# A change to a kernel

A Trainium2 kernel in raw Bass. Each change is traced through the code before it is run; then its result is given, and at the end why.

## The inputs

From the reference program:

~~~python
D_MODEL = 1024
BATCH = 1
SEQ = 256
DEPTH = 2
HEAD_DIM = 64
ROPE_THETA = 10000.0
A_Q_HEADS = 8
A_KV_HEADS = 2
A_WINDOW = 128
A_BLOCK = 128
B_Q_HEADS = 8
B_Q_RANK = 256
B_IDX_HEADS = 8
B_IDX_DIM = HEAD_DIM
B_TOPK_MAX = 256
B_QBLOCK = 128
C_HEADS = 16
C_BLOCK = 256
C_TOPK = 3
C_QCHUNK = 16
D_FF = 4 * D_MODEL
N_EVEN = (DEPTH + 1) // 2
N_ODD = DEPTH // 2
DN_ALPHA = (2 * DEPTH) ** 0.25
DN_BETA = (8 * DEPTH) ** -0.25
LN_EPS = 1e-5
RMS_EPS = 1e-6
AB_WIDTHS = (A_Q_HEADS * HEAD_DIM, A_KV_HEADS * HEAD_DIM, A_KV_HEADS * HEAD_DIM,
             B_Q_RANK, HEAD_DIM, HEAD_DIM, B_IDX_DIM, B_IDX_HEADS)
AB_IN_WIDTH = sum(AB_WIDTHS)
AB_MIX_WIDTH = (A_Q_HEADS + B_Q_HEADS) * HEAD_DIM
C_WIDTH = C_HEADS * HEAD_DIM
N_A_LAYERS = DEPTH // 2
N_B_LAYERS = DEPTH - N_A_LAYERS
HGRN_EXPAND = 128
HGRN_HEADS = D_MODEL // HGRN_EXPAND
HGRN_DK = HGRN_EXPAND
HGRN_DV = D_MODEL // HGRN_HEADS
HGRN_CHUNK = 64
MLA_HEADS = 16
MLA_NOPE = 128
MLA_ROPE = 64
MLA_V = 128
def setup_inputs(seed=0):
    out = dict(first_inputs(seed))
    for name, value in second_inputs(seed + 1).items():
        if name != "x":
            out[name + "_2"] = value
    return out
def setup_inputs(seed=0):
    import zlib
    import numpy as np
    out = dict(_drawn_inputs(seed))
    spreads = {}
    factors = {'ab_q_norm': 8.0,
     'ab_sinks': 6.295,
     'hgrn_norm_2': 3.351,
     'hgrn_g_norm_2': 4.693,
     'mla_norm_2': 8.0,
     'mla_q_norm_2': 8.0,
     'kv_in_norm_2': 8.0,
     'kv_norm_2': 8.0,
     'final_norm_2': 8.807,
     'mlp_norm_2': 4.258}
    for name, (base, spread) in spreads.items():
        noise = np.random.default_rng([zlib.crc32(name.encode()), seed]).standard_normal(out[name].shape)
        drawn = base * np.exp(spread * noise) if base else spread * noise
        out[name] = __import__('jax').numpy.asarray(drawn.astype(out[name].dtype))
    for name, factor in factors.items():
        out[name] = (out[name] * factor).astype(out[name].dtype)
    return out
~~~

## The kernel

This version passes the check below. Parts that the changes do not touch are left out, as marked.

~~~python
import math
import concourse.bass as bass
from concourse import mybir
from contextlib import ExitStack
D = 1024
SEQ = 256
P = 128
TT = SEQ // P
KT = D // P
HD = 64
D_FF = 4 * D
HEADS_A, KV_A, HEADS_B, HEADS_C = 8, 2, 8, 16
TOPK = min(256, SEQ // 4)
IDX_HEADS = 8
HG_HEADS = 8
# ... lines 16 to 23 left out
AB = 0
M0 = AB + 11
CU = M0 + 32
M1 = CU + 16
HG = M1 + 32
M2 = HG + 20
ML = M2 + 32
M3 = ML + 18
UNITS = M3 + 32
PAIRS = D_FF // 256
COL = {}
# ... lines 35 to 56 left out
ADAW = HTF + 2048
ADAC = ADAW + 3 * D
# ... lines 59 to 64 stand in the diff
    return A[:, at:at + 2 * D]
def two_block_kernel(nc, stream, ada_w, ada_b, x, x_t, pos, cols, ln_g, ln_b, sinks, g_norm, final_norm,
# ... lines 67 to 72 left out
    with ctx:
        def sb(name, shape, dt=f32):
            return ctx.enter_context(nc.sbuf_tensor(name, shape, dt))
        def sem(name):
            return ctx.enter_context(nc.semaphore(name))
# ... lines 78 to 84 left out
        A = sb("A", [P, ARENA])
        ident = sb("ident", [P, P])
        perm = sb("perm", [P, P])
        ones = sb("ones", [P, P])
# ... lines 89 to 94 left out
        silu_c = sb("silu_c", [P, KT])
# ... lines 96 to 112 left out
        B = [banks[:, i, :] for i in range(8)]
        def arena(at, *shape):
            n = 1
            for s in shape:
                n *= s
            v = A[:, at:at + n]
            if len(shape) == 2:
                v = v.rearrange("p (a b) -> p a b", a=shape[0])
            return v
        def two(v):
            return v.rearrange("p (a b) -> p a b", a=2)
        hTf = arena(HTF, KT, SEQ)
        cT_f = arena(HTF + 1024, 2, SEQ)
        ada_acc, gate_r = arena(ADAC, 3 * D), arena(GATE, D)
        ANGLES = SCR + 6 * D
        START_CONSTS = HTF + 3 * 512
        gate_bufs = [((0, 2), X[:, :, :].rearrange("p t d -> p (t d)")), ((2, 5), arena(ADAW, 3 * D)),
                     ((5, 7), arena(SCR + 2 * D, 2 * D)), ((7, 8), arena(HTF, D))]
        gate_w = [buf[:, D * i:D * i + D] for (k0, k1), buf in gate_bufs for i in range(k1 - k0)]
# ... lines 132 to 138 stand in the diff
        R_hi, R_lo = R[:, 0], R[:, 1]
        u_hi = [R[:, 0, 2 * i:2 * i + 2, :] for i in range(2)]
        u_lo = [R[:, 1, 2 * i:2 * i + 2, :] for i in range(2)]
        AB_QK = SCR
        AB_TOK = SCR + 16 * 256
# ... lines 144 to 150 left out
        C_V, C_QK = SCR, SCR + 2048
        C_TMP = C_QK + 4096
        H_Q, H_K, H_F, H_V, H_G, H_ST = 0, 2048, 4096, 6144, 8192, 10240
# ... lines 154 to 157 left out
        L_QN, L_KN, L_QR, L_KR, L_V = 2048, 6144, 10240, 12288, 12544
# ... lines 159 to 165 left out
        m8, iw = arena(AB_MASK + 192, 2, 8), arena(AB_MASK + 208, TT, IDX_HEADS)
# ... lines 167 to 169 left out
        raw_full = [sem(f"raw_full{i}") for i in range(SLOTS)]
        ld_start = [sem(f"ld_start{i}") for i in range(START_BUFS)]
        (hi_done, lo_done, unit_done, fill_done, fill_read, u_ready, v_step, y_done, y_read, rstd_ready,
# ... lines 173 to 178 stand in the diff
            "ld_fn"))
        (consts_ready, c_exp, ang_ready, trig_done, ada_used, gate_used, acc_zero, pool_zero, ada_col, col_ready, gate_ps, gate_read, turn_f,
         turn_ps, roped, s_done, max_done, exp_done, t_done, pt_done, pv_done, o_done) = map(sem, (
            "consts_ready", "c_exp", "ang_ready", "trig_done", "ada_used", "gate_used", "acc_zero", "pool_zero", "ada_col", "col_ready", "gate_ps",
            "gate_read", "turn_f", "turn_ps", "roped", "s_done", "max_done", "exp_done", "t_done", "pt_done", "pv_done",
            "o_done"))
        (ix_ps, ix_relu, ix_used, chosen, e_done, silu_done, lb_in, lb_exp, lv_ps, lv_used, s01_done, ho_ps, ho_sq, ho_read, sq_done, half_ready, staged, o_ready,
         out_ready, stored, duo_scores, duo_max, duo_exp, duo_diag, duo_turned, duo_probs, duo_out, duo_hi, duo_ready) = map(sem, (
# ... lines 187 to 191 left out
        def duo(g):
            buf = [A[:, HTF + 768 * (g % 2) + 384 * e:][:, 0:384] for e in range(2)]
            if g < 8:
# ... lines 195 to 197 left out
                q, k, mask, units = ((g, 4 + kv, "band", (AB + 1, AB + 2, AB + 5 + kv)) if g < 4 else
# ... lines 199 to 204 left out
            return dict(q=q, k=k, v=v, p=buf, diag=[q, k], mask="causal", units=(CU + j, CU + 4 + 2 * j, CU + 5 + 2 * j),
                        bank=0 if c == 6 else 4, to=[t_[:, c, :] for t_ in (R_hi, R_lo)])
        def head(n):
            pp = A[:, HTF + 384 * (n % 2):][:, 0:384], A[:, HTF + 768 + 384 * (n % 2):][:, 0:384]
            return dict(qk=[(tile_at(L_QN, n), tile_at(L_KN, n), 0, NOPE),
                            (tile_at(L_QR, n // 2), tile_at(L_KR, 0), 64 * (n % 2), ROPE)],
                        v=[A[:, L_V + 2 * D * t + 128 * n:][:, 0:128] for t in range(TT)], o=tile_at(L_QN, n), pp=pp,
                        units=(ML + 1, ML + 4) + ((ML + 3, ML + 5, ML + 6) if n < 8 else (ML + 7, ML + 8, ML + 9)))
        O_TILES = {"hg": [tile_at(H_F, j) for j in range(8)],
                   "la": [tile_at(L_QN, j) for j in range(8)], "lb": [tile_at(L_QN, 8 + j) for j in range(8)]}
        STAGE = {"hg": (HTF, HTF + 512), "la": (TURNED, TURNED), "lb": (HTF, HTF + 512)}
# ... lines 216 to 218 left out
        def fills(u, form, src, reader, dsts):
# ... lines 220 to 226 stand in the diff
            return [("rest", u)]
        def downs(u0, groups, after=None):
            s, n_ = [], len(groups)
            for j, g in enumerate(groups):
                if j < n_ - 2:
                    s += [("down", u0 + j, g, j == 0)] + (after or {}).get(j, []) + rest(u0 + j + SLOTS)
            return s + [("last", u0 + n_ - 2, groups[-2:])]
        def ab_steps():
# ... lines 235 to 242 left out
            s += rope(4) + [("gate_sum", 4, 2)] + rest(AB + 5)
# ... lines 244 to 250 stand in the diff
            s += fills(AB + 5, "T", "h", "rope", [AB_TMP]) + some(2) + rope(10)
            s += [("index", h) for h in range(3)] + rest(AB + 8)
            s += fills(AB + 6, "T", "h", "rope", [AB_TMP]) + some(2) + rope(0)
            s += [("index", h) for h in range(3, IDX_HEADS)] + rope(2) + rest(AB + 9)
            for i in range(8 + DUO_LAG):
                s += [("duo", i, 0, 8)]
                if i < TOPK // 16:
# ... lines 258 to 264 stand in the diff
            return s + downs(AB + 7, [0, 1, 2, 3], {0: whole(1, 6), 1: whole(1, 7)})
        def c_steps():
            s = []
            for j in range(4):
                s += fills(CU + j, "N", "h", "plain", [arena(C_V, TT, D)[:, :, 256 * j:256 * j + 256]])
# ... lines 270 to 304 left out
        def mla_steps():
# ... lines 306 to 322 left out
            s += fills(ML + 6, "T", "cq", "plain", [A[:, L_QN + 512 * i:][:, 0:512] for i in range(4)]) + rest(ML + 10)
            late = fills(ML + 7, "T", "ckv", "plain", [A[:, L_KN + 2048 + 512 * i:][:, 0:512] for i in range(4)])
            late += values(ML + 8, 1)
            late += fills(ML + 9, "T", "cq", "plain", [A[:, L_QN + 2048 + 512 * i:][:, 0:512] for i in range(4)])
            for n in range(MLA_HEADS + LAG):
                s += [("head", n)]
                take = 2 if n % 2 else 1
                s, late = s + late[:take], late[take:]
                if n in (3, 6, 8):
                    s += rest({3: ML + 11, 6: ML + 12, 8: ML + 13}[n])
                if n in (11, 13, 15, 17):
                    s += turn_pair("la", (n - 11) // 2)
            assert not late
            return s + downs(ML + 10, list(range(8)), {0: turn_pair("lb", 0) + turn_pair("lb", 1),
                                                       1: turn_pair("lb", 2) + turn_pair("lb", 3)})
        own = lambda name, at=0: (vec[:, COL[name] + at:COL[name] + at + KT], zero8)
        mod = (sc_c, bi_c)
        def bound(b, what, last_unit, sb_, second=None, lead=()):
# ... lines 341 to 354 stand in the diff
        def D_unit(u0, k):
            return u0 + (2 * k + 2 if k < PAIRS - 1 else 2 * PAIRS - 1)
# ... lines 357 to 359 left out
        def _(sp):
            def load(u, s):
                sp.dma_start(raw[:, s, :], stream[u]).then_inc(raw_full[s], 16)
            def load_start(k):
                if k >= START_BUFS:
                    sp.wait_ge(ada_used, adas_before(0, k - START_BUFS + 1))
                sp.dma_start(START_BUF(A, k), ada_w[0, k, :, 0:2 * D]).then_inc(ld_start[k % START_BUFS], 16)
# ... lines 367 to 382 left out
            for (k0, k1), buf in gate_bufs[:-1]:
                sp.dma_start(buf.rearrange("p (k n) -> p k n", n=D),
                             ada_w[0, k0:k1, :, 2 * D:3 * D].rearrange("k p n -> p k n")).then_inc(ld_gate, 16)
# ... lines 386 to 401 left out
        def _(pe):
            n = dict(fill=0, rope=0, turn=0, plain=0, e=0, pair=0, c=0, gates=0, y=0, norm=0, half=0, f=4, staged=0)
            held = {}
# ... lines 405 to 407 left out
            def claim(b):
                if b in held:
                    pe.wait_ge(*held[b])
# ... lines 411 to 420 left out
            def fill(u, part, parts, form, src, reader):
# ... lines 422 to 426 left out
                if u not in led:
# ... lines 428 to 430 left out
                    if u and src != "R":
                        pe.wait_ge(pair_ready, made[src])
# ... lines 433 to 439 left out
                    else:
                        for a in range(1 if form == "Th" else 2):
                            o = bank[:, 256 * a:256 * a + 256]
                            for k in range(kts):
# ... lines 444 to 447 left out
                                if form == "N":
                                    at = P * a
                                    last = mm3(o, hh[:, k, at:at + P], hl[:, k, at:at + P], wh[:, k, 0:256],
                                               wl[:, k, 0:256], k == 0, k == kts - 1)
                                else:
                                    at = 256 * part + P * a
# ... lines 454 to 461 left out
            def lead(units):
                for t in range(TT):
                    if t == 1:
                        groups(1)
                    for i, u in enumerate(units):
# ... lines 467 to 471 left out
                        for k in range(KT):
                            if i == 0 and k % 4 == 0:
                                pe.wait_ge(pair_ready, n["pair"] - 1 + k // 4)
                            at = P * t
# ... lines 476 to 594 left out
            def pv(k):
# ... lines 596 to 599 left out
                pt = h["pp"][1]
                pe.matmul(B[7][:, 0:P], pt[:, 0:P], h["v"][0], start=True, stop=True, skip_group_check=True)
# ... lines 602 to 608 stand in the diff
                        claim((f0 + kp) % 2)
                    else:
                        pe.wait_ge(fill_read, k + (p0 - 1))
                    pe.wait_ge(lo_done, u + 1)
                    wh = w_hi[:, s, :].rearrange("p (k n) -> p k n", k=KT)
                    wl = w_lo[:, s, :].rearrange("p (k n) -> p k n", k=KT)
                    for a in range(2):
                        for kt in range(KT):
                            if isinstance(k, int) and k == 0 and a == 0 and kt % 4 == 0:
                                pe.wait_ge(pair_ready, n["pair"] - 1 + kt // 4)
                            last = mm3(B[(f0 + kp) % 2][:, 256 * a:256 * a + 256],
                                       wh[:, kt, P * a:P * a + P], wl[:, kt, P * a:P * a + P],
                                       hT_hi[:, kt, :], hT_lo[:, kt, :], kt == 0, kt == KT - 1)
                    last.then_inc(unit_done, 1)
                def dn(k, kp, u, s, first=False):
                    pe.wait_ge(lo_done, u + 1)
                    pe.wait_ge(u_ready, PAIRS * m + k + 1)
                    down(u, s, u_hi[kp], u_lo[kp], first)
                for k in range(2):
                    up(k, k, T_unit(u0, k), T_unit(u0, k) % SLOTS)
                pe.wait_ge(y_read, n["y"])
                pe.wait_ge(gate_read, n["gates"])
                dn(0, 0, D_unit(u0, 0), D_unit(u0, 0) % SLOTS, first=True)
                with pe.Fori(0, LOOPS) as i:
                    for j in range(2):
                        ut, ud = T_unit(u0, 2 + j), D_unit(u0, 1 + j)
                        up(2 * i + (2 + j), j, 4 * i + ut, ut % SLOTS)
                        dn(2 * i + (1 + j), (1 + j) % 2, 4 * i + ud, ud % SLOTS)
                k = PAIRS - 2
                up(k, k % 2, T_unit(u0, k), T_unit(u0, k) % SLOTS)
# ... lines 639 to 644 stand in the diff
                          lambda: pe.wait_ge(u_ready, PAIRS * m + k + 1))
                n["fill"] += PAIRS
                n["plain"] += PAIRS
                for j in range(2):
                    held[(f0 + j) % 2] = (fill_read, n["plain"] - 1 + j)
            def gate(first=False):
                if n["y"]:
                    pe.wait_ge(y_read, n["y"] - 2)
                if first:
                    pe.wait_ge(gate_used, KT)
                acc = gate_r if first else ada_acc[:, 2 * D:3 * D]
                for h in range(2):
                    m = pe.matmul(B[4 + h][:, :], ones[:, :], acc[:, 512 * h:512 * h + 512], start=True, stop=True)
                m.then_inc(gate_ps, 1)
                n["gates"] += 1
            pe.wait_ge(consts_ready, 1)
            for step in STEPS:
# ... lines 662 to 664 left out
                elif kind == "finish":
                    pe.wait_ge(ada_used, adas_before(a[0], KT))
                    claim(3)
                    for j in range(2 * KT):
# ... lines 669 to 675 stand in the diff
                elif kind == "rope":
                    pe.wait_ge(turn_f, n["turn"] + 1)
# ... lines 678 to 681 left out
                    held[2] = (roped, n["turn"])
# ... lines 683 to 691 left out
                elif kind == "index":
                    h = a[0]
                    if h == 0:
                        pe.wait_ge(*ready[(AB + 3, 0)])
                        pe.wait_ge(*ready[(AB + 4, 1)])
                        pe.wait_ge(gate_read, n["gates"])
# ... lines 698 to 706 left out
                elif kind == "duo":
                    g, first, last = a
                    if g == first:
                        pe.wait_ge(gate_read, n["gates"])
                        if n["y"]:
                            pe.wait_ge(y_read, n["y"])
# ... lines 713 to 722 left out
                elif kind == "head":
                    k = a[0]
                    if k == 0:
                        pe.wait_ge(y_read, n["y"])
# ... lines 727 to 739 left out
                elif kind in ("down", "last"):
                    u, g = a[0], a[1]
                    if kind == "down" and a[2]:
                        if n["y"]:
                            pe.wait_ge(y_read, n["y"])
                        pe.wait_ge(gate_read, n["gates"])
# ... lines 746 to 761 left out
                        down_last(u, [rows_of(g_) for g_ in g], lambda: None)
# ... lines 763 to 768 stand in the diff
                            n["half"] += 1
# ... lines 770 to 782 stand in the diff
                        if l == 0:
                            pe.wait_ge(silu_done, 8)
                            if g == 0 and n["y"]:
                                pe.wait_ge(y_read, n["y"])
# ... lines 787 to 798 left out
                elif kind == "hg_out":
                    t = a[0]
                    if t == 0:
                        pe.wait_ge(lv_used, 2 * LEVELS)
                        pe.wait_ge(*ready[(HG + 11, 0)])
# ... lines 804 to 824 left out
        def _(act):
# ... lines 826 to 831 left out
            def ahead(u, i=0):
# ... lines 833 to 835 left out
                hi(4 * i + v if not isinstance(i, int) else v, v % SLOTS, i + (v // SLOTS + 1))
            def turned(b, j, scale, bias):
# ... lines 838 to 840 left out
                for i in range(4):
                    k = 4 * (j % 2) + i
                    ins = act.activation(hTf[:, k, P * t:P * t + P], B[b][:, P * i:P * i + P], ACT.Identity,
                                         scale=scale[:, k:k + 1], bias=bias[:, k:k + 1])
                ins.then_inc(pair_f, 1)
            def normalise(t, rms):
                n["rstd"] += 1
                act.wait_ge(rstd_ready, n["rstd"])
                bias = zero8[:, 0:1] if rms else nmr[:, t:t + 1]
                c = slice(512 * t, D)
                act.activation(N[:, t, c], X[:, t, c], ACT.Identity, scale=rstd[:, t:t + 1], bias=bias).then_inc(n_ready, 1)
            def load_ada(s, k, part, i=0):
                act.wait_ge(ada_used, adas_before(s, k - 1, part + 1) if isinstance(i, int) else
# ... lines 854 to 869 stand in the diff
                    if not (isinstance(k, int) and PAIRS * m + k < 2):
                        act.wait_ge(u_ready, k + (PAIRS * m - 1))
                    act.activation(u_f[:, kp, :], B[(f0 + kp) % 2][:, :], ACT.Relu).then_inc(fill_read, 1)
                relu(0, 0, T_unit(u0, 0))
                ahead(T_unit(u0, 0))
                relu(1, 1, T_unit(u0, 1))
                ahead(T_unit(u0, 1))
# ... lines 877 to 899 stand in the diff
            act.wait_ge(acc_zero, 1)
            act.dma_start(ada_acc[0:1, 0:2 * D], ada_b[0:1, 0:2 * D]).then_inc(ld_bias, 16)
            act.wait_ge(acc_zero, 2)
            act.dma_start(gate_r[0:1, :], ada_b[0:1, 2 * D:3 * D]).then_inc(ld_gate, 16)
# ... lines 904 to 906 left out
            for step in STEPS:
                kind, a = step[0], step[1:]
                if kind == "finish" and a[0] == 0:
                    act.wait_ge(ld_xt, 16)
                    act.wait_ge(col_ready, 1)
                    for j in range(4):
                        for k in (2 * j, 2 * j + 1):
                            ins = act.activation(hTf[:, k, :], hTf[:, k, :], ACT.Identity, scale=sc_c[:, k:k + 1],
                                                 bias=bi_c[:, k:k + 1])
# ... lines 916 to 919 left out
                    act.dma_start(buf, ada_w[0, k0, :, 2 * D:3 * D]).then_inc(ld_gate, 16)
                elif kind == "angles":
                    act.wait_ge(ang_ready, 1)
                    for i, dst in enumerate((sinT, cosT)):
# ... lines 924 to 936 stand in the diff
                        ada_begin(1)
                elif kind == "begin":
                    ada_begin(a[0])
                elif kind == "fill":
                    u, part, parts, form, src, reader, dst = a
# ... lines 942 to 948 left out
                    if u == ML + 5 and part == 0:
# ... lines 950 to 1043 left out
                elif kind == "turn":
# ... lines 1045 to 1052 left out
                    at = STAGE[name][j % 2]
                    act.activation(A[:, at:at + 512], B[j][:, :], ACT.Copy).then_inc(pair_f, 1)
                elif kind == "rows":
# ... lines 1056 to 1062 left out
                    act.dma_start(rows[:, 0, :], ln_g[layer, j].partition_broadcast(P)).then_inc(ld_row, 16)
                    act.dma_start(rows[:, 1, :], ln_b[layer, j].partition_broadcast(P)).then_inc(ld_row, 16)
                elif kind == "final_row":
                    act.wait_ge(pair_turned, n["pair"] - 4)
                    act.dma_start(rows[:, 0, :], final_norm.partition_broadcast(P)).then_inc(ld_fn, 16)
                elif kind == "down":
                    ahead(a[0])
                elif kind == "bound":
                    b, what, last_unit, scales, second, _ = a
                    rms = b >= 4
                    act.wait_ge(pair_ready, n["pair"])
                    def square(t):
                        if what == "lnrms":
                            act.wait_ge(x_ready, TT * n["x"] + t + 1)
                        for h in range(2):
                            if what != "lnrms":
                                act.wait_ge(y_read, 4 * b + 2 * t + h + 1)
# ... lines 1080 to 1082 left out
                    if what == "lnrms":
# ... lines 1084 to 1086 left out
                        rms = True
                    for t in range(TT):
                        if b >= 4 and t == 0:
                            square(t)
                        normalise(t, rms)
# ... lines 1092 to 1101 left out
                            ahead(last_unit - 1 + t)
                    SECOND = second
# ... lines 1104 to 1110 stand in the diff
                    act.dma_start(gn_r, g_norm.partition_broadcast(P)).then_inc(ld_gn, 16)
                    act.dma_start(cosT[:, :], rope_2[:, 0, :]).then_inc(ld_rope2, 16)
# ... lines 1113 to 1139 left out
        def _(v):
# ... lines 1141 to 1198 left out
            def ada(s, k, part):
                c = slice(D * part, D * part + D)
# ... lines 1201 to 1207 stand in the diff
                    v.wait_ge(ada_used, adas_before(s, k - 1, part + 1))
# ... lines 1209 to 1216 stand in the diff
                    v.wait_ge(v_step, step + 1)
                    if u_free is not None:
                        v.wait_ge(unit_done, u_free + 1)
                    v.tensor_copy(u_hi[kp], two(u_f[:, kp, :])).then_inc(v_step, 1)
                    v.wait_ge(v_step, step + 2)
# ... lines 1222 to 1227 stand in the diff
                    zero_acc()
# ... lines 1229 to 1234 stand in the diff
                        low_ahead(T_unit(u0, 2 + j), i)
# ... lines 1236 to 1247 stand in the diff
                    st += 2
                    if s_ada:
                        for part in range(3):
                            ada(s_ada, KT - PAIRS + k, part)
                    if T_unit(u0, k) + SLOTS < UNITS:
                        low_ahead(T_unit(u0, k))
                    if k < PAIRS - 1 and D_unit(u0, k - 1) + SLOTS < UNITS:
                        low_ahead(D_unit(u0, k - 1))
                n["step"], n["plain"] = st, p0 + PAIRS
# ... lines 1257 to 1260 left out
            link(v.memset(ones[:, :], 1.0))
            v.wait_ge(c_exp, 1)
            link(v.tensor_scalar(tmp_c[:, 0, :], silu_c[:, :], 1.0, None, ALU.add))
            link(v.reciprocal(tmp_c[:, 1, :], tmp_c[:, 0, :]))
            link(v.tensor_tensor(silu_c[:, :], tmp_c[:, 1, :], vec[:, 0:KT], ALU.mult))
# ... lines 1266 to 1271 left out
            v.memset(gate_r, 0.0).then_inc(acc_zero, 1)
# ... lines 1273 to 1296 left out
            def finish(s):
# ... lines 1298 to 1302 left out
                else:
# ... lines 1304 to 1308 left out
                    v.tensor_tensor(bi_c[:, :], tmp_c[:, 1, :], shift, ALU.add).then_inc(col_ready, 1)
            for step in STEPS:
# ... lines 1311 to 1321 left out
                elif kind == "gate_sum":
                    v.wait_ge(ld_gate, 16 * (len(gate_bufs) + 1))
                    for i, k in enumerate(a[1:]):
                        v.scalar_tensor_tensor(out=gate_r, in0=gate_w[k], scalar=silu_c[:, k:k + 1], in1=gate_r,
# ... lines 1326 to 1334 stand in the diff
                    n["plain"] += reader == "plain"
                    if reader == "plain":
                        n["u"][u] = n["plain"]
                    if reader in ("silu", "forget", "gate"):
# ... lines 1339 to 1342 left out
                        if reader == "silu":
                            v.scalar_tensor_tensor(out=dst, in0=e, scalar=1.0, in1=dst, op0=ALU.add,
                                                   op1=ALU.mult).then_inc(silu_done, 1)
                        elif reader == "gate":
                            link(v.scalar_tensor_tensor(out=dst, in0=two(e), scalar=1.0, in1=dst, op0=ALU.add,
# ... lines 1348 to 1353 left out
                        else:
# ... lines 1355 to 1359 left out
                            v.tensor_scalar(k, f, -1.0, 1.0, ALU.mult, ALU.add).then_inc(silu_done, 1)
                elif kind == "rope":
# ... lines 1362 to 1379 left out
                    v.tensor_tensor(d, d, tb, ALU.add).then_inc(roped, 1)
# ... lines 1381 to 1435 left out
                elif kind == "duo":
# ... lines 1437 to 1449 left out
                    if g < last:
                        b, at = 2 * (g % 2), duo(g)["bank"]
# ... lines 1452 to 1483 left out
                elif kind == "turn":
                    name, j = a
                    at, c = STAGE[name][j % 2], slice(2 * j, 2 * j + 2)
                    split(two(A[:, at:at + 512]), *(t_[:, c, :] for t_ in TURN_TO[name]))
                elif kind == "bound":
                    b, what, last_unit, _, second, lead = a
                    if b == 0:
                        v.wait_ge(ld_x, 16)
                    def residual(t, halves=(0, 1)):
                        for h in halves:
                            if (t, h) == (1, 1):
                                v.wait_ge(unit_done, last_unit + 1)
# ... lines 1496 to 1498 left out
                            if b < 4:
                                ins = v.tensor_tensor(N[:, t, c], y[:, :], gate_r[:, c], ALU.mult)
                            else:
                                ins = v.tensor_tensor(X[:, t, c], y[:, :], X[:, t, c], ALU.add)
                            ins.then_inc(y_read, 1)
                            n["y"] += 1
                            v.wait_ge(y_read, n["y"])
                            if b < 4:
                                link(v.scalar_tensor_tensor(out=X[:, t, c], in0=X[:, t, c], scalar=ALPHA, in1=N[:, t, c],
                                                            op0=ALU.mult, op1=ALU.add))
                            if b < 4 or t == 1:
                                (link if h else mark)(v.bn_stats(bn[:, t, h, :], X[:, t, c]))
                    def half(rms):
# ... lines 1512 to 1531 left out
                    def affine(t):
# ... lines 1533 to 1536 left out
                        v.tensor_tensor(X[:, t, :], X[:, t, :], rows[:, 1, :], ALU.add).then_inc(x_ready, 1)
# ... lines 1538 to 1566 left out
                    for t in range(TT if what != "lnrms" else 0):
# ... lines 1568 to 1578 left out
                        if t == 1 and what in ("ln", "rms") and not lead:
                            split_tile(0, hT_hi, hT_lo)
                    if what == "final":
                        v.wait_ge(half_ready, n["half"])
                        v.wait_ge(ld_fn, 16)
                        for t in range(TT):
                            normalised()
                            v.tensor_tensor(N[:, t, :], N[:, t, :], rows[:, 0, :], ALU.mult).then_inc(out_ready, 1)
# ... lines 1587 to 1594 left out
                        n["n"] += TT
                    if what != "final":
# ... lines 1597 to 1603 stand in the diff
                    l0, l1 = vec[:, COL["lb"]:COL["lb"] + KT], vec[:, COL["lb"] + KT:COL["lb"] + 2 * KT]
                    link(v.tensor_tensor(tmp_c[:, 2, :], l0, l1, ALU.max))
# ... lines 1606 to 1608 left out
                    link(v.tensor_tensor(tmp_c[:, 0, :], tmp_c[:, 2, :], tmp_c[:, 3, :], ALU.add))
                    link(v.reciprocal(tmp_c[:, 1, :], tmp_c[:, 0, :]))
                    link(v.tensor_tensor(lb_c[:, 0, :], tmp_c[:, 2, :], tmp_c[:, 1, :], ALU.mult))
                    link(v.tensor_scalar(lb_c[:, 1, :], lb_c[:, 0, :], -0.5, 0.5, ALU.mult, ALU.add))
                    link(v.tensor_scalar(lb_c[:, 0, :], lb_c[:, 0, :], 0.5, 0.5, ALU.mult, ALU.add))
# ... lines 1614 to 1646 left out
                elif kind == "hg_out":
                    t = a[0]
                    o = A[:, H_F:H_F + 2048].rearrange("p (h t v) -> p h t v", h=HG_HEADS, t=TT)[:, :, t, :]
                    gate = arena(H_G, TT, D)[:, t, :].rearrange("p (h v) -> p h v", h=HG_HEADS)
# ... lines 1651 to 1662 left out
                    v.tensor_tensor(o, o, gate, ALU.mult).then_inc(o_ready, 1)
def kernel(**inputs):
# ... lines 1665 to 1674 left out
    def mlp(w1, w2):
        up, dn = wide(w1), tall(w2)
        order = [up[0]]
        for k in range(1, PAIRS):
            order += [up[k], dn[k - 1]]
        return np.stack(order + [dn[PAIRS - 1]])
# ... lines 1681 to 1749 left out
~~~

## The check

Each version is built for the chip and then run in the instruction-level simulator with its race detector on. The run must end, and the outputs must be finite and agree with the reference within bounds. A version can fail by a data race, a semaphore race, a deadlock, NaN or inf, wrong values, a read of memory that it has not written, or a refusal by the build. The simulator fills memory that was never written with NaN and refuses most reads of bytes that still belong to an earlier tile. The race detector takes semaphore waits and drains, with what follows from them, as order. Queue order serves between TensorE's matmuls and transposes, except in the row-tile case below; on another engine it does not order a compute instruction's write after an earlier compute instruction's read, whatever the distance. It also counts as data races, when nothing orders them, two engines on one PSUM bank and 32-partition quadrant, reads included; two matmuls from different row tiles of one tiling mode into one bank and quadrant; and two Pool instructions in which different Q7 cores both read or both write the same 16 partitions, the cores being counted from each operand's start partition. A wait on an engine's compute instruction covers its earlier compute instructions. Most reads of SBUF or PSUM bytes last written under another tensor's name are refused, padding included.

## Change 1, to the kernel above

~~~diff
--- before.py
+++ after.py
@@ -59,6 +59,7 @@
 GATE = ADAC + 3 * D
 SCR = GATE + D
 ARENA = SCR + 7424
+SUMS = (2, 2, 3, 2)
 START_BUFS = 4
 def START_BUF(A, k):
     at = (ADAW, SCR, SCR + 2 * D, SCR + 4 * D)[k % START_BUFS]
@@ -132,7 +133,8 @@
         def ada_part(part):
             return arena(ADAW + D * part, D)
         def adas_before(s_, k=0, part=0):
-            return (2 * KT + 3 * KT * (s_ - 1) if s_ else 0) + (3 if s_ else 2) * k + part
+            return KT * (0, 2, 4, 7)[s_] + SUMS[s_] * k + part
+        late_w = [arena(SCR + 5120 + D * i, D) for i in range(2)]
         N = arena(SCR, TT, D)
         rows = arena(SCR + 2048, 2, D)
         u_f = arena(SCR + 4096, 2, 512)
@@ -173,6 +175,8 @@
          n_ready, pair_turned, pair_f, pair_ready, x_ready) = map(sem, (
             "hi_done", "lo_done", "unit_done", "fill_done", "fill_read", "u_ready", "v_step", "y_done", "y_read",
             "rstd_ready", "n_ready", "pair_turned", "pair_f", "pair_ready", "x_ready"))
+        ld_late = [sem(f"ld_late{i}") for i in range(2)]
+        late_used, late_bias, late_zero = map(sem, ("late_used", "late_bias", "late_zero"))
         ld_adas = [sem(f"ld_ada{i}") for i in range(3)]
         (ld_const, ld_row, ld_gate, ld_level, ld_bias, ld_sink, ld_vec, ld_pos, ld_x, ld_xt, ld_gn, ld_rope2, ld_fn) = map(sem, (
             "ld_const", "ld_row", "ld_gate", "ld_level", "ld_bias", "ld_sink", "ld_vec", "ld_pos", "ld_x", "ld_xt", "ld_gn", "ld_rope2",
@@ -220,7 +224,7 @@
             return [("fill", u, i, len(dsts), form, src, reader, d) for i, d in enumerate(dsts)]
         LAG, DUO_LAG = 3, 2
         def whole(s_, k):
-            return [("ada", s_, k, part) for part in range(3)]
+            return [("ada", s_, k, part) for part in range(SUMS[s_])]
         def turn_pair(name, j):
             return [("turn", name, j)]
         def rest(u):
@@ -244,7 +248,7 @@
             f = fills(AB + 4, "T", "cq_ab", "rope", [AB_TMP] * 4)
             s += [f[0]] + rope(6) + rest(AB + 6) + [("gate_sum", 5, 3), f[1]] + rope(12) + [("gate_sum", 6, 4), f[2]]
             s += rope(14) + rest(AB + 7) + [("gate_sum", 7, 7), f[3]] + rope(8) + [("gate0",)]
-            ada_parts = [("ada", 1, k, part) for k in range(6) for part in range(3)]
+            ada_parts = [("ada", 1, k, part) for k in range(6) for part in range(2)]
             def some(n_):
                 taken, ada_parts[:] = ada_parts[:n_], ada_parts[n_:]
                 return taken
@@ -258,7 +262,7 @@
                     s += [("topk",)] * 2
                 if i == TOPK // 16 - 1:
                     s += [("chosen",)]
-                s += some(1 if i < TOPK // 16 else 2)
+                s += some(1)
                 if i == 6:
                     s += rest(AB + 10)
             s += some(len(ada_parts)) + [("rows", 0, 0)]
@@ -341,14 +345,14 @@
             return [("bound", b, what, last_unit, sb_, second, lead)]
         STEPS = [("start",), ("finish", 0)] + ab_steps()
         STEPS += [("finish", 1)] + bound(0, "ln", AB + 10, mod) + [
-            ("gate", 1), ("rows", 0, 1), ("mlp", 0, M0, 2)]
+            ("rows", 0, 1), ("mlp", 0, M0, 2, 1)]
         STEPS += [("finish", 2)] + bound(1, "ln", M0 + 31, mod, lead=(CU, CU + 1)) + [("gate", 2)] + c_steps()
         STEPS += [("finish", 3)] + bound(2, "ln", CU + 15, mod) + [
-            ("gate", 3), ("rows", 1, 1), ("mlp", 1, M1, None)]
+            ("rows", 1, 1), ("mlp", 1, M1, None, 3)]
         STEPS += bound(3, "lnrms", M1 + 31, own("hgrn"), lead=(HG, HG + 1)) + hg_steps()
-        STEPS += bound(4, "rms", HG + 19, own("mlp")) + [("mlp", 2, M2, None)]
+        STEPS += bound(4, "rms", HG + 19, own("mlp")) + [("mlp", 2, M2, None, None)]
         STEPS += bound(5, "rms", M2 + 31, own("kv_in"), own("mla"), lead=(ML,)) + mla_steps()
-        STEPS += bound(6, "rms", ML + 17, own("mlp", 8)) + [("final_row",), ("mlp", 3, M3, None)]
+        STEPS += bound(6, "rms", ML + 17, own("mlp", 8)) + [("final_row",), ("mlp", 3, M3, None, None)]
         STEPS += bound(7, "final", M3 + 31, None)
         def T_unit(u0, k):
             return u0 + (2 * k - 1 if k else 0)
@@ -602,7 +606,7 @@
                 pe.matmul(B[7][:, P:2 * P], pt[:, P:2 * P], h["v"][0], start=True, stop=False, skip_group_check=True)
                 pe.matmul(B[7][:, P:2 * P], pt[:, 2 * P:3 * P], h["v"][1], start=False, stop=True,
                           skip_group_check=True).then_inc(pv_done, 1)
-            def mlp(m, u0):
+            def mlp(m, u0, s_gate):
                 f0, p0 = n["fill"], n["plain"]
                 def up(k, kp, u, s):
                     if isinstance(k, int) and k < 2:
@@ -639,6 +643,13 @@
                 dn(k - 1, (k - 1) % 2, D_unit(u0, k - 1), D_unit(u0, k - 1) % SLOTS)
                 k = PAIRS - 1
                 up(k, k % 2, T_unit(u0, k), T_unit(u0, k) % SLOTS)
+                if s_gate:
+                    pe.wait_ge(late_used, KT * (m + 1))
+                    for h in range(2):
+                        mm = pe.matmul(B[2 + h][:, :], ones[:, :], gate_r[:, 512 * h:512 * h + 512], start=True, stop=True)
+                    mm.then_inc(gate_ps, 1)
+                    n["gates"] += 1
+                    held[3] = (gate_read, n["gates"])
                 weights(D_unit(u0, k))
                 pe.wait_ge(u_ready, PAIRS * m + k)
                 down_last(D_unit(u0, k - 1), [(u_hi[j], u_lo[j]) for j in ((k - 1) % 2, k % 2)],
@@ -669,7 +680,7 @@
                         m = pe.matmul(B[3][:, j:j + 1], ada_acc[:, P * j:P * j + P], ones[:, 0:1], start=True, stop=True)
                     m.then_inc(ada_col, 1)
                     held[3] = (col_ready, a[0] + 1)
-                elif kind == "gate0" or kind == "gate" and a[0] == 2:
+                elif kind in ("gate0", "gate"):
                     gate(kind == "gate0")
                 elif kind == "fill":
                     fill(*a[0:6])
@@ -763,6 +774,7 @@
                 elif kind == "bound":
                     b, what, _, _, second, units = a
                     n["y"] += 2 * TT
+                    pe.wait_ge(gate_read, n["gates"])
                     if what != "final":
                         if what == "lnrms":
                             n["norm"] += TT
@@ -770,13 +782,11 @@
                         groups(0)
                         if units:
                             lead(units)
-                        elif b < 3:
-                            gate()
-                        if not units:
+                        else:
                             groups(1)
                         made["h"] = n["pair"]
                 elif kind == "mlp":
-                    mlp(a[0], a[1])
+                    mlp(a[0], a[1], a[3])
                 elif kind == "level":
                     l = a[0]
                     for g in range(2):
@@ -854,16 +864,21 @@
                             3 * i + adas_before(s, k - 1, part + 1))
                 src = ada_w[s, k + i] if isinstance(i, int) else ada_w[s, i + k]
                 act.dma_start(ada_part(part), src[:, D * part:D * part + D]).then_inc(ld_adas[part], 16)
+            def load_late(s, k, used, i=0):
+                act.wait_ge(late_used, used)
+                src = ada_w[s, k] if isinstance(i, int) else ada_w[s, i + k]
+                at = k if isinstance(i, int) else 0
+                act.dma_start(late_w[at], src[:, 2 * D:3 * D]).then_inc(ld_late[at], 16)
             def ada_begin(s):
                 if s == 1:
                     act.wait_ge(pool_zero, 1)
                 else:
                     act.wait_ge(acc_zero, s + 1)
                 act.dma_start(ada_acc[0:1, :], ada_b[s:s + 1, :]).then_inc(ld_bias, 16)
-                for part in range(3):
+                for part in range(SUMS[s]):
                     act.wait_ge(ada_used, adas_before(s))
                     act.dma_start(ada_part(part), ada_w[s, 0, :, D * part:D * part + D]).then_inc(ld_adas[part], 16)
-            def mlp(m, u0, s_ada):
+            def mlp(m, u0, s_ada, s_gate):
                 f0 = n["fill"]
                 def relu(k, kp, u):
                     act.wait_ge(unit_done, u + 1)
@@ -877,23 +892,39 @@
                 ahead(D_unit(u0, 0))
                 if s_ada:
                     ada_begin(s_ada)
+                if s_gate:
+                    act.wait_ge(late_zero, m + 1)
+                    act.dma_start(gate_r[0:1, :], ada_b[s_gate:s_gate + 1, 2 * D:3 * D]).then_inc(late_bias, 16)
+                    for k in range(2):
+                        load_late(s_gate, k, KT * m)
                 with act.Fori(0, LOOPS) as i:
                     for j in range(2):
                         relu(2 * i + (2 + j), j, 4 * i + T_unit(u0, 2 + j))
                         ahead(T_unit(u0, 2 + j), i)
                         ahead(D_unit(u0, 1 + j), i)
                         if s_ada and j == 0:
-                            for part in range(3):
+                            for part in range(SUMS[s_ada]):
                                 load_ada(s_ada, 1, part, i)
+                        if s_gate and j == 0:
+                            load_late(s_gate, 2, i + (KT * m + 2), i)
                 for k in (PAIRS - 2, PAIRS - 1):
                     relu(k, k % 2, T_unit(u0, k))
                     ahead(T_unit(u0, k))
                     if k < PAIRS - 1:
                         ahead(D_unit(u0, k - 1))
                         if s_ada:
-                            for part in range(3):
+                            for part in range(SUMS[s_ada]):
                                 load_ada(s_ada, KT - 1, part)
+                if s_gate:
+                    gate_rows(2)
                 n["fill"] += PAIRS
+            def gate_rows(b):
+                act.wait_ge(gate_ps, n["gates"] + 1)
+                act.wait_ge(y_read, 4 * n["gates"]) if n["gates"] else None
+                for h in range(2):
+                    ins = act.activation(gate_r[:, 512 * h:512 * h + 512], B[b + h][:, :], ACT.Identity, bias=ones[:, 0:1])
+                ins.then_inc(gate_read, 1)
+                n["gates"] += 1
             act.dma_start(sink_r[:, :], sinks.partition_broadcast(P)).then_inc(ld_sink, 16)
             act.wait_ge(ld_vec, 16)
             act.activation(silu_c[:, :], vec[:, 0:KT], ACT.Exp, scale=-1.0).then_inc(c_exp, 1)
@@ -924,13 +955,7 @@
                         ins = act.activation(dst[:, :], arena(ANGLES + SEQ * (2 + i), SEQ), ACT.Sin)
                     ins.then_inc(trig_done, 1)
                 elif kind in ("gate", "gate0"):
-                    act.wait_ge(gate_ps, n["gates"] + 1)
-                    act.wait_ge(y_read, 4 * n["gates"]) if n["gates"] else None
-                    for h in range(2):
-                        ins = act.activation(gate_r[:, 512 * h:512 * h + 512], B[4 + h][:, :], ACT.Identity,
-                                             bias=ones[:, 0:1])
-                    ins.then_inc(gate_read, 1)
-                    n["gates"] += 1
+                    gate_rows(4)
                     if n["gates"] == 1:
                         act.dma_start(X[:, :, :], x.rearrange("(t p) d -> p t d", p=P)).then_inc(ld_x, 16)
                     if n["gates"] == 1:
@@ -1104,7 +1129,7 @@
                     if a[0] < 4:
                         n["x"] += 1
                 elif kind == "mlp":
-                    mlp(a[0], a[1], a[2])
+                    mlp(a[0], a[1], a[2], a[3])
                 elif kind == "hg_start":
                     act.wait_ge(pair_ready, n["pair"])
                     act.dma_start(A[:, H_E:H_E + LEVELS * P], consts[:, 4 * P:]).then_inc(ld_level, 16)
@@ -1201,7 +1226,7 @@
                 if s == 0 and part == 0:
                     v.wait_ge(ld_start[k % START_BUFS], 16 * (k // START_BUFS + 1))
                 if s:
-                    v.wait_ge(ld_adas[part], 16 * (KT * (s - 1) + k + 1))
+                    v.wait_ge(ld_adas[part], 16 * ((0 if part == 2 else KT * (s - 1)) + k + 1))
                 if k == 0:
                     v.wait_ge(ld_bias, 16 * (s + 1))
                 else:
@@ -1209,8 +1234,16 @@
                 w = ada_part(part) if s else START_BUF(A, k)[:, c]
                 v.scalar_tensor_tensor(out=ada_acc[:, c], in0=w, scalar=silu_c[:, k:k + 1], in1=ada_acc[:, c],
                                        op0=ALU.mult, op1=ALU.add).then_inc(ada_used, 1)
-            def mlp(m, u0, s_ada):
+            def mlp(m, u0, s_ada, s_gate):
                 p0, st = n["plain"], n["step"]
+                def late(k, used, i=0):
+                    at = k if isinstance(i, int) else 0
+                    col = silu_c[:, k:k + 1] if isinstance(i, int) else silu_c[:, bass.ds(i + k, 1)]
+                    loads = 16 * (7 * m + 1) if at == 0 else 16 * (m + 1)
+                    v.wait_ge(ld_late[at], loads if isinstance(i, int) else 16 * i + (loads + 16))
+                    v.wait_ge(late_used, used)
+                    v.scalar_tensor_tensor(out=gate_r, in0=late_w[at], scalar=col, in1=gate_r,
+                                           op0=ALU.mult, op1=ALU.add).then_inc(late_used, 1)
                 def square(k, kp, step, u_free):
                     v.wait_ge(fill_read, k + (p0 + 1))
                     v.tensor_tensor(u_f[:, kp, :], u_f[:, kp, :], u_f[:, kp, :], ALU.mult).then_inc(v_step, 1)
@@ -1222,6 +1255,8 @@
                     v.tensor_tensor(u_lo[kp], two(u_f[:, kp, :]), u_hi[kp], ALU.subtract).then_inc(u_ready, 1)
                 def low_ahead(u, i=0):
                     low(4 * i + (u + SLOTS), u % SLOTS)
+                if s_gate:
+                    v.memset(gate_r, 0.0).then_inc(late_zero, 1)
                 square(0, 0, st, None)
                 square(1, 1, st + 2, None)
                 if s_ada:
@@ -1229,6 +1264,10 @@
                     v.wait_ge(ld_bias, 16 * (s_ada + 1))
                 for u in range(u0, u0 + 3):
                     low_ahead(u)
+                if s_gate:
+                    v.wait_ge(late_bias, 16 * (m + 1))
+                    for k in range(2):
+                        late(k, KT * m + k)
                 with v.Fori(0, LOOPS) as i:
                     for j in range(2):
                         square(2 * i + (2 + j), j, 4 * i + (st + 4 + 2 * j), 4 * i + D_unit(u0, j))
@@ -1236,12 +1275,14 @@
                         if s_ada and j == 0:
                             for part in range(3):
                                 c = slice(D * part, D * part + D)
-                                v.wait_ge(ld_adas[part], 16 * i + 16 * (KT * (s_ada - 1) + 1))
+                                v.wait_ge(ld_adas[part], 16 * i + 16 * ((0 if part == 2 else KT * (s_ada - 1)) + 1))
                                 v.wait_ge(ada_used, 3 * i + adas_before(s_ada))
                                 v.scalar_tensor_tensor(out=ada_acc[:, c], in0=ada_part(part),
                                                        scalar=silu_c[:, bass.ds(i, 1)], in1=ada_acc[:, c],
                                                        op0=ALU.mult, op1=ALU.add).then_inc(ada_used, 1)
                         low_ahead(D_unit(u0, 1 + j), i)
+                        if s_gate and j == 1:
+                            late(2, i + (KT * m + 2), i)
                 st += 4 + 4 * LOOPS
                 for k in (PAIRS - 2, PAIRS - 1):
                     square(k, k % 2, st, D_unit(u0, k - 2))
@@ -1326,9 +1367,8 @@
                                                op0=ALU.mult, op1=ALU.add).then_inc(gate_used, 1)
                         v.wait_ge(gate_used, a[0] + i + 1)
                 elif kind in ("gate", "gate0"):
-                    n["gates"] += 1
-                    v.wait_ge(gate_ps, n["gates"])
-                    if n["gates"] == 3:
+                    if kind == "gate":
+                        v.wait_ge(gate_ps, a[0] + 1)
                         zero_acc()
                 elif kind == "fill":
                     u, part, parts, form, src, reader, dst = a
@@ -1597,7 +1637,7 @@
                         for u in (last_unit + SLOTS - 1, last_unit + SLOTS):
                             low(u, u % SLOTS)
                 elif kind == "mlp":
-                    mlp(a[0], a[1], a[2])
+                    mlp(a[0], a[1], a[2], a[3])
                 elif kind == "hg_start":
                     v.wait_ge(ld_level, 16)
                     link(v.tensor_copy(level_m[:, :, :], arena(H_E, LEVELS, P)))
~~~

### Trace

1. Hunks in order.
- `SUMS` gives 2, 2, 3, 2 ada parts per s. `adas_before` becomes KT*(0,2,4,7)[s] + SUMS[s]*k + part. `late_w` is two [128,1024] views at SCR+5120 and SCR+6144.
- New semaphores: `ld_late[0..1]`, `late_used`, `late_bias`, `late_zero`.
- `whole` and `ada_parts` shrink; the duo loop takes `some(1)`.
- STEPS: gates 1 and 3 leave the step list, and `mlp` gains `s_gate` (1, 3, None, None).
- PE: a gate matmul into banks 2 and 3 late in `mlp`; a `gate_read` wait in `bound`; `gate()` removed from `bound`.
- Act: `load_late`, `gate_rows`, and bias and weight DMAs in `mlp`.
- Vector: `late`, a memset of `gate_r`, a new `ld_adas` base for part 2, and the removal of the per-gate `gate_ps` wait except for gate 2.

2. Do the `ada_used` counts agree? s=0 ends at 16, s=1 at 32, s=2 at 56, s=3 at 72. The bases 16, 32, 56 match. `ada_parts` holds 12 items, and `whole(1, 6)` and `whole(1, 7)` give 4 more, so s=1 adds 16. s=2 runs in mlp 0, whose vector loop keeps `range(3)` and `3*i`, right for SUMS[2]=3. The c_steps lines for s=3 are left out. Part 2 is loaded only for s=2, so base 0 for `ld_adas[2]` is right; parts 0 and 1 keep KT*(s-1).

3. `late` by hand. PAIRS=16, and the loop covers k=2..13 in pairs, so LOOPS=6. With m=0: k=0 waits `ld_late[0]`>=16 and k=1 waits `ld_late[1]`>=16. In the loop, i=0 waits 32 on slot 0, a middle trip i=3 waits 80, and i=5 waits 112. Slot 0 had 7 loads, or 112. With m=1 the first wait is 16*(7+1)=128. Counts match. `late_used` reaches 8, then 16, which is PE's `KT * (m + 1)`. The column is `bass.ds(i + k, 1)`, 2 to 7.

4. May a load overwrite a slot still being read? `load_late(s_gate, 2, i + (KT * m + 2), i)` waits for 2 at i=0, so k=0 and k=1 are finished. At i=5 it waits for 7, so k=6 is finished. Act makes this wait in trip i at j=0 and vector supplies it in trip i-1 at j=1, after a relu that act already issued. No cycle.

5. Space: `u_f` ends at SCR+5120 and `late_w` ends at SCR+7168, below SCR+7424. `rows` ends at SCR+4096. The first load follows `late_zero`, incremented by vector after the preceding bound. The step 3 counts hold over valid buffers.

6. `gate_r` at its start: `v.memset(gate_r, 0.0).then_inc(late_zero, 1)` comes after the residual reads, each closed by `v.wait_ge(y_read, n["y"])`. Act's bias DMA waits `late_zero`, and vector waits `late_bias` before `late(0)`. Each accumulation waits for the previous `late_used`. PE reads after all eight, and act overwrites after `gate_ps`. This part is ordered.

7. Zeroing `ada_acc`: in mlp 0 nothing reads part 2 for s=1 any more, and `finish` reads only 2*KT blocks. For gate 2 vector waits `gate_ps, a[0] + 1`, i.e. 3: gate0, the mlp 0 gate, gate 2. That count is right.

8. Banks 2 and 3: `up` uses 0 and 1, `down` 4 to 7. Earlier transposes in 2 or 3 were read by vector or act, and PE waits `pair_ready` in `up`. Afterwards `held[3]` and the new `pe.wait_ge(gate_read, n["gates"])` in `bound` guard both banks before the next groups. Act's `y_read` wait is 4 in mlp 0 and 12 in mlp 1, both already met by the bounds before. No deadlock here.

9. Who orders act's write of the new `gate_r` before vector's residual reads it? Before the change PE waited `gate_read` ahead of `dn(0, 0, ...)`, so every `y_done` implied that the rows were written. Now that wait in mlp counts only earlier gates, because `n["gates"] += 1` comes after the last `up`. `down_last` follows with waits on `u_ready`; the new `gate_read` wait stands in `bound`, after all the downs.

10. Bound 1: `("finish", 2)` stands between mlp 0 and bound 1. PE does `claim(3)`, which is `(gate_read, 2)`, before it increments `ada_col`, and vector's finish has to consume those columns. If its left-out lines wait on `ada_col`, that gives the order gate_rows, PE, vector, residual.

11. Bound 3: the list is `("mlp", 1, M1, None, 3)]` followed directly by `bound(3, "lnrms", ...)`. No finish stands between. Act: relu(15), `gate_rows(2)` waits `gate_ps`>=4, writes `gate_r`, and increments `gate_read` to 4. PE: gate matmul, `weights`, `down_last`, y increments, and only then `gate_read`>=4. Vector: square(15), then residual(0) runs `v.tensor_tensor(N[:, t, c], y[:, :], gate_r[:, c], ALU.mult)` after the down output is ready. Its known predecessors on act are the relus through `fill_read` and casts issued earlier; none follows `gate_rows`.

12. Can another edge close it? `v.wait_ge(unit_done, last_unit + 1)` is a PE increment and applies only to (1,1). `n_ready` and `pair_f` come after residual(0). Three lines before the multiply are left out; they must set `c` and `y` and await `y_done`. No printed vector line waits on `gate_read`. The downs probably take longer than act's two activations, so values may come out right, but between act and vector the detector accepts only waits and drains, with what follows from them, as order.

13. Weighing: the counts, slots, banks and zeroing hold. The open access is vector's read of `gate_r` in bound 3 against act's write in `gate_rows(2)` at the end of mlp 1, whose old order through PE was removed when the gate moved. An unseen wait in the left-out lines could still close it. The forecast is a data race on `gate_r`.

Verdict before the run: it fails with a data race (chance of passing: 30 in 100).

### Result

The version failed with a data race.

~~~text
RaceCondition: Single-core race (core 0)
READ(A) without proper synchronization with prior op WRITE(A) which is Activation instruction #233, but this READ is only synchronized with Activation instructions through #232.
Prior Instruction I-6717 : ACT Activation wait:S[y_read]>=4 out=[dt.float32@A_set+8192:[[16640, 128], [1, 512]]] in=[dt.float32@banks_set+1024:[[4096, 128], [1, 512]], dt.float32@ones_set:[[128, 128], [1, 1]], 1, 0] func=ActivationFunctionType.Identity 
Current Instruction I-8690 : DVE TensorTensor wait:S[y_done]>=4 out=[dt.float32@A_set+9216:[[16640, 128], [1, 512]]] in=[dt.float32@banks_set+2048:[[4096, 128], [1, 512]], dt.float32@A_set+8192:[[16640, 128], [1, 512]]] op=AluOpType.mult  update:S[y_read]++1
~~~

## Trying a fix

Steps 9 and 11 found this missing edge. `READ(A)` is `I-8690`, a residual multiply, and the write is `I-6717` in `gate_rows(2)`; `S[y_read]>=4` makes it mlp 0's, so bound 1 races too. Vector must await `gate_read` in each of bounds 0 to 3.

~~~diff
--- before.py
+++ after.py
@@ -1530,4 +1530,6 @@
                     if b == 0:
                         v.wait_ge(ld_x, 16)
+                    if b < 4:
+                        v.wait_ge(gate_read, b + 1)
                     def residual(t, halves=(0, 1)):
                         for h in halves:
~~~

Act raises `gate_read` to 1, 2, 3 and 4 for `gate0`, mlp 0, `gate` 2 and mlp 1, so `b + 1` names the gate that bound b multiplies by. The next increment follows `y_read` of that bound, so the count cannot race. No cycle appears, since `gate_rows` needs only `gate_ps` and earlier reads. The remaining risk is a hidden fault around the left-out lines, such as the reuse of the `late_w` bytes; passing is still the likelier outcome. Chance of passing: 77 in 100.

The patched version passed the check.

The pass confirms that the missing order is supplied; the patched version was not run on a chip. The patch cures the fault and keeps the late gate.

"Vector must await `gate_read` in each of bounds 0 to 3" is too wide: before bounds 0 and 2, PE's first `down` step already awaits `gate_read`. For bound 2 this rests on the code of that step alone, since the end of `c_steps` is among the left-out lines. PE could wait before `down_last` instead, which would hold the downs.

## Why change 1 failed

The Trainium skill's architecture page gives the rule: engines run in parallel and synchronise only through semaphores.

Before the change `gate()` preceded the mlp, and PE's `gate_read` wait before `dn(0, 0, ...)` carried the order to Vector. The change issues the gate matmul after the last `up`, so that wait counts only earlier gates, and PE's next `gate_read` wait stands after the downs. Vector's wait on `y_done` therefore no longer implies that `gate_rows(2)` has finished.

A chip is exposed to the same missing order and could multiply by rows not yet replaced. Whether the downs usually hide it was not run.

The trace in hindsight. The forecast of a data race on `gate_r` was right, and steps 9 and 11 decided it.

Step 13 is false in "The open access is vector's read of `gate_r` in bound 3". The failing write belongs to mlp 0, since mlp 1's would wait for 12. Bound 1 was open too, and came first.

Step 10 rested on left-out lines: "If its left-out lines wait on `ada_col`". The result shows that finish 2 gave no such order before this read; why is not printed.

The recounts of steps 3 and 5 and the wait counts of step 8 hold. Bound 3, which the message does not report, is covered in the patched version by the wait for 4.

To carry over. When a producer step moves later on one engine, find the wait through which a third engine had carried its completion to the reader. Check it at every use, and do not excuse one use by a step whose waits are not printed.
